# A change to a kernel

A Trainium2 kernel in raw Bass. Each change is traced through the code before it is run; then its result is given, and at the end why.

## The inputs

From the reference program:

~~~python
D_MODEL = 1024
BATCH = 1
SEQ = 512
DEPTH = 1
D_MIX = D_MODEL
ATTN_WIDTH = D_MIX // 2
SSM_WIDTH = D_MIX - ATTN_WIDTH
QK_NOPE_DIM = 128
QK_ROPE_DIM = 64
V_HEAD_DIM = 128
N_ATTN_HEADS = ATTN_WIDTH // V_HEAD_DIM
Q_RANK = D_MODEL // 4
KV_RANK = D_MODEL // 8
ROPE_THETA = 10000.0
Q_BLOCK = 128
SSM_GROUP_CH = 16
SSM_GROUPS = SSM_WIDTH // SSM_GROUP_CH
SSM_STATE = 64
DT_MIN = 1e-3
DT_MAX = 1e-1
EPS = 1e-6
SPLITS = (Q_RANK, KV_RANK, QK_ROPE_DIM, ATTN_WIDTH, SSM_WIDTH, SSM_WIDTH)
D_IN = sum(SPLITS)
DEPTH_2 = 2
HEAD_DIM = 64
N_NSA_HEADS = 8
N_NSA_KV = 2
NSA_GROUP = N_NSA_HEADS // N_NSA_KV
N_FOX_HEADS = 8
MIX_WIDTH = (N_NSA_HEADS + N_FOX_HEADS) * HEAD_DIM
N_BRANCH = 3
CMP_LEN = 32
CMP_STRIDE = 16
CMP_HIDDEN = 256
SEL_BLOCK = 64
SEL_TOPK = 16
WINDOW = 512
SEL_Q_BLOCK = 32
ROPE_THETA_2 = 500000.0
ROPE_DIMS = HEAD_DIM // 4
D_FF = 4 * D_MODEL
NORM_EPS = 1e-6
NEG_INF = -1e30
FORCED_SCORE = 1e4
NSA_Q_COLS = N_NSA_HEADS * HEAD_DIM
def setup_inputs(seed=0):
    out = dict(first_inputs(seed))
    for name, value in second_inputs(seed + 1).items():
        if name != "x":
            out[name + "_2"] = value
    return out
def setup_inputs(seed=0):
    import zlib
    import numpy as np
    out = dict(_drawn_inputs(seed))
    spreads = {}
    factors = {'s5_lam_re': 200.0,
     'b_glu': 8.0,
     'b_nsa_gate_2': 36.326,
     'cmp_pos_k_2': 8.0,
     'cmp_b1_k_2': 64.0,
     'cmp_b2_k_2': 200.0,
     'cmp_b1_v_2': 8.0,
     'cmp_b2_v_2': 6.528,
     's5_lam_im': 24.896,
     's5_log_dt': 26.168,
     's5_b_re': 34.376,
     's5_b_im': 34.432,
     's5_c_re': 34.008,
     's5_c_im': 34.472}
    for name, (base, spread) in spreads.items():
        noise = np.random.default_rng([zlib.crc32(name.encode()), seed]).standard_normal(out[name].shape)
        drawn = base * np.exp(spread * noise) if base else spread * noise
        out[name] = __import__('jax').numpy.asarray(drawn.astype(out[name].dtype))
    for name, factor in factors.items():
        out[name] = (out[name] * factor).astype(out[name].dtype)
    return out
~~~

## The kernel

This version passes the check below. Parts that the changes do not touch are left out, as marked.

~~~python
from contextlib import ExitStack
from collections import namedtuple
import numpy as np
import concourse.bass as bass
from concourse import mybir
F32 = mybir.dt.float32
F32R = mybir.dt.float32r
I32 = mybir.dt.int32
ALU = mybir.AluOpType
ACT = mybir.ActivationFunctionType
AX_X = mybir.AxisListType.X
P = 128
SEQ = 512
D = 1024
T = SEQ // P
KD = D // P
EPS = 1e-6
Q_RANK, KV_RANK, ROPE1 = 256, 128, 64
H1, NOPE, VD = 4, 128, 128
WIDE = 512
G, CH, ST = 32, 16, 64
L = 8
NC = SEQ // L
NQ, GQ = 4, 8
SCALE1 = float(NOPE + ROPE1) ** -0.5
# ... lines 26 to 28 left out
CMP_LEN, CMP_STRIDE, CMP_HID = 32, 16, 256
NCMP = (SEQ - CMP_LEN) // CMP_STRIDE + 1
# ... lines 31 to 39 left out
NS = 8
# ... lines 41 to 47 left out
    half = HD // 4 // 2
# ... lines 49 to 55 left out
def swap_matrix(block, half, sign=1.0):
# ... lines 57 to 62 left out
def constants():
# ... lines 64 to 66 left out
    tok = np.arange(SEQ).reshape(T, P).T
# ... lines 68 to 90 left out
        self.free = []
# ... lines 92 to 101 stand in the diff
PI2_A = 6.28125
PI2_B = float(np.float32(int((TWO_PI - PI2_A) * 2 ** 22) / 2 ** 22))
# ... lines 104 to 109 left out
def one_units(a, unit, colblock, quad, t_blocks, sem):
# ... lines 111 to 113 left out
    quad("gs", [((0, 512), t_blocks(w, (c_gs, c_gs + 512)))], sem.gs_ps, T)
    quad("za", [((0, 448), t_blocks(w, (c_q, 448)))], sem.za_ps, T)
    quad("ga", [((0, 512), t_blocks(w, (c_ga, c_ga + 512)))], sem.ga_ps, T)
# ... lines 117 to 121 left out
    unit("uq", 4, pieces, sem.rq_ps, 2)
    unit("ukv", 1, [(None, a["w_ukv"][0])], sem.v1_ps, T)
    quad("glu", [((0, 512), t_blocks(a["w_glu"][0], (0, 512)))], sem.glu_ps, T)
    for half in range(2):
        quad(f"wo{half}", [((0, 512), t_blocks(a["w_out"][0], (512 * half, 512 * half + 512)))], sem.out_ps, 6 + 2 * half)
def build(nc, a, out, first=True, second=True):
# ... lines 128 to 140 left out
    with ExitStack() as ctx:
        sem = namedtuple("Semaphores", names)(*[ctx.enter_context(nc.semaphore("s_" + n)) for n in names])
# ... lines 143 to 146 left out
        psum = ctx.enter_context(nc.psum_tensor("ps", [P, 8, 512], F32))
        ps = [psum[:, b, :] for b in range(8)]
        X = sb("X", T, D)
        at_HT = nc.sbuf_base
        HT = sb("HT", KD, SEQ)
        at_WR = nc.sbuf_base
        WR = sb("WR", NS, 1024)
        ident, swap2 = sb("ident", P), sb("swap2", P)
# ... lines 155 to 170 left out
        BIGW = 28672
        at_BIG = nc.sbuf_base
        BIG = sb("BIG", BIGW)
        def parts(name, byte, *free):
            return nc.alloc_sbuf_tensor_at(name, [P, *free], F32R, offset=byte)
        HT_R, WR_R = parts("HT_R", at_HT, KD, SEQ), parts("WR_R", at_WR, NS, 1024)
        def carve(at, *shape):
            n = int(np.prod(shape))
            assert at + n <= BIGW, (at, n)
            v = BIG[:, at:at + n]
            if len(shape) == 2:
                v = v.rearrange("p (a b) -> p a b", b=shape[1])
            if len(shape) == 3:
                v = v.rearrange("p (a b c) -> p a b c", b=shape[1], c=shape[2])
            return v
# ... lines 186 to 190 left out
        Y = carve(8192, T, D)
# ... lines 192 to 203 left out
        HL_MIX = [carve(17408, KD, SEQ), parts("HL_MIX", at_BIG + 4 * 17408, KD, SEQ)]
# ... lines 205 to 213 left out
        R_PRE1, R_QN, R_KVN, R_AO, R_SO = 0, 8, 10, 11, 15
# ... lines 215 to 283 left out
        def block_of(name, pe, width=P):
            return arrived(pe, name).rearrange("p (k c) -> p k c", c=width)
# ... lines 286 to 338 left out
        def product(out_, w, x, start, stop):
            nc.tensor.matmul(out_, w[0], x[0], start=start, stop=False)
            nc.tensor.matmul(out_, w[0], x[1], start=False, stop=False)
            return nc.tensor.matmul(out_, w[1], x[0], start=False, stop=stop)
# ... lines 343 to 373 left out
        def norm_evacuate_one(engine, queue, t, half):
            i = 2 * t + half
            queue.wait_ge(sem.xT, i + 1)
            for k in range(4):
                src = ps[norm_bank(0, t, half)][:, P * k:P * k + P].rearrange("p (c i) -> p i c", i=L)
                dst = HT[:, 4 * half + k, :].rearrange("p (i c) -> p i c", i=L)[:, :, t * (P // L):(t + 1) * (P // L)]
# ... lines 380 to 408 left out
        MIX_ORDER = ((0, 0), (1, 0), (0, 1), (1, 1), (2, 0), (3, 0), (2, 1), (3, 1))
        MLP_ORDER = tuple((t, half) for half in range(2) for t in range(T))
        def in_bank(t, half):
            return 4 * (1 - half) + t
# ... lines 413 to 418 left out
        def post_square(act, w, e, ready):
# ... lines 420 to 425 left out
            nc.scalar.activation(junk2, ps[post_bank(w, t, half)][:], ACT.Square,
                                 accum_out=pss[:, t, half:half + 1]).then_inc(sem.post_sq, 1)
# ... lines 428 to 525 left out
        if first:
            GA, GS = carve(0, T, WIDE), carve(2048, T, WIDE)
            ZT = carve(4096, 4, SEQ)
            YP = carve(6144, T, WIDE)
            ZN = postg[:].rearrange("p (a n) -> p a n", a=2)
# ... lines 531 to 536 left out
            TMP = BIG[:, 17664:17664 + 1152]
# ... lines 538 to 543 left out
            CN = carve(25472, 4, P)
# ... lines 545 to 551 stand in the diff
            LDT = BIG[:, 28176:28240]
            CRE, CIM = BIG[:, 28240:28304], BIG[:, 28304:28368]
            DT_ = BIG[0:CH, 28368:28400]
# ... lines 555 to 561 stand in the diff
            PR1, PT1 = carve(18432, 2, SEQ), carve(19456, 2, SEQ)
# ... lines 563 to 569 stand in the diff
            col = sb("col", 8)
            rows1 = sb("rows1", P, parts=R_NORM)
            swap1, turn = sb("swap1", P), sb("turn", P)
            ass, ams, ars = sb("ass", 2, T), sb("ams", T), sb("ars", 2, T)
        def one_params_dma(act):
            for i, n in enumerate(("s5_lam_re", "s5_lam_im")):
# ... lines 576 to 578 left out
            act.dma_start(LDT, a["s5_log_dt"].rearrange("a d g -> a (d g)").to_broadcast([P, DG])).then_inc(sem.par_in, 16)
            for dst, n in ((col, "c_col"), (swap1, "c_swap1"), (turn, "c_turn")):
                act.dma_start(dst[:], a[n]).then_inc(sem.par_in, 16)
            act.dma_start(DROW, a["s5_d"][0].rearrange("(g h) -> g h", h=CH)).then_inc(sem.par_in, 16)
        def one_bc_dma(act, q):
            if q:
                act.wait_ge(sem.b_bar, q)
                act.wait_ge(sem.cT_ps, q)
            gs_ = slice(GQ * q, GQ * q + GQ)
            for d in range(2):
                re, im = (a[n][0, d, gs_].rearrange("g p h -> p g h") for n in ("s5_b_re", "s5_b_im"))
                for dst, parts in ((B1_, (re, im)), (B2_, (im, re))):
                    for o in range(2):
                        act.dma_start(dst[ST * o:ST * o + ST, GQ * d:GQ * d + GQ, :], parts[o]).then_inc(sem.bc_in, 16)
                re, im = (a[n][0, d, gs_].rearrange("g h p -> (g h) p") for n in ("s5_c_re", "s5_c_im"))
                for order, parts in enumerate(((re, im), (im, re))):
# ... lines 595 to 600 stand in the diff
            pe.wait_ge(sem.hT, 8)
            pe.wait_ge(sem.par_in, N_PAR)
            for i in range(2):
                nc.tensor.transpose(ps[6][:, DG * i:DG * i + DG], LAM[:, i, :], ident[0:DG, 0:DG])
            nc.tensor.transpose(ps[6][0:CH, P:P + G], DROW, ident[0:G, 0:G]).then_inc(sem.par_ps, 1)
            def natural(name, bank, m, width, done, k_from=0, k_to=KD):
                wv = block_of(name, pe, 512)
                for k in range(k_from, k_to):
                    last = nc.tensor.matmul(ps[bank][:, 0:width], HT[:, k, P * m:P * m + P], wv[:, k, 0:width],
                                            start=(k == 0), stop=(k == KD - 1))
# ... lines 611 to 638 stand in the diff
            turn_rows(pe)
            pe.wait_ge(sem.u_sb, T)
            for b in range(4):
                for g in range(8):
                    last = nc.tensor.transpose(ps[b][:, NC * g:NC * g + NC], U8[:, 8 * b + g, :], ident[0:NC, 0:NC])
                last.then_inc(sem.uT_ps, 1)
            pe.wait_ge(sem.par_exp, 1)
            gs(0)
# ... lines 647 to 653 left out
            gs(1, 6, 7)
            s5_pe_taps(pe, 0, 1)
            gs(1, 7, 8)
            s5_pe_minus_i(pe, 0, 1, 0)
            s5_pe_minus_i(pe, 0, 1, 1)
            gs(2)
            s5_pe_outputs(pe, 0)
            s5_pe_front(pe, 1, 0)
# ... lines 662 to 720 stand in the diff
            mix_pe(pe)
        def s5_pe_c(pe, q):
# ... lines 723 to 725 left out
            for j in range(4):
                last = nc.tensor.transpose(ps[5][:, P * j:P * j + P], CN[:, j, :], ident[:])
# ... lines 728 to 795 left out
        def glu_pe(pe):
            pe.wait_ge(sem.ge, 1)
            for m in range(T):
                pe.wait_ge(sem.v1, m + 1)
                for k in range(4):
                    last = nc.tensor.transpose(ps[m][:, P * k:P * k + P], YG[:, m, P * k:P * k + P], ident[:])
                last.then_inc(sem.geT_ps, 1)
            wv = block_of("glu", pe, 512)
            for m in range(T):
                pe.wait_ge(sem.geT, m + 1)
                if m == 0:
                    pe.wait_ge(sem.rq, 2)
                    pe.wait_ge(sem.rope_done, 3)
# ... lines 809 to 814 stand in the diff
            for h in range(H1):
# ... lines 816 to 820 left out
                last.then_inc(sem.qn_ps, 1)
            for r in range(2):
                for k in range(2):
                    c = 768 * k + 512 + P * r
                    last = nc.tensor.matmul(ps[4 + r][:], wq[:, c:c + P], ZT[:, k, :], start=(k == 0), stop=(k == 1))
# ... lines 826 to 864 stand in the diff
                    if w == 0:
# ... lines 866 to 868 left out
                        pe.wait_ge(sem.a_pT, w - 1)
# ... lines 870 to 875 stand in the diff
                    pe.wait_ge(sem.a_pT, w + 1)
                    if m == 0 and h >= 2:
                        pe.wait_ge(sem.a_o, h - 1)
                    for b in range(T):
                        last = nc.tensor.matmul(ps[5 + h % 2][:, P * m:P * m + P], PT1[:, w % 2, P * b:P * b + P],
# ... lines 881 to 909 stand in the diff
        def reduce_angle(x, t1, t2):
            dve_link(TS(t1, x, 1.0 / TWO_PI, ROUND, ALU.mult, ALU.add))
            dve_link(TS(t1, t1, ROUND, None, ALU.subtract))
            for part in (PI2_A, PI2_B, PI2_C):
                dve_link(nc.vector.scalar_tensor_tensor(x, t1, -part, x, ALU.mult, ALU.add))
            dve_link(TS(t1, x, PI_SAFE, -PI_SAFE, ALU.min, ALU.max))
            dve_link(TS(t2, t1, -1.0, None, ALU.mult))
# ... lines 917 to 925 left out
        def one_params(dve):
# ... lines 927 to 936 left out
            dve.wait_ge(sem.trig, 2)
# ... lines 938 to 1048 left out
        def s5_main(dve, q):
# ... lines 1050 to 1071 left out
            for d in range(2):
# ... lines 1073 to 1076 left out
                TT2(flat(SV, d), flat(SV, d), ps[2 + d][:], ALU.subtract).then_inc(sem.turned, 1)
                dve.wait_ge(sem.turned, 4 * q + d + 3)
            nc.vector.tensor_copy(DK[:, 0, 0:1], DK[:, 0, 0:1]).then_inc(sem.state, 1)
        def s5_outputs(act, q):
            for b in range(2):
                act.wait_ge(sem.yT_ps, 2 * q + b + 1)
                src = ps[4 - 2 * b][0:NC, :].rearrange("p (g m i n) -> p i m g n", g=4, m=T, i=2)
                for i in range(2):
                    c = CH * (GQ * q + 4 * b)
                    dst = YP[NC * i:NC * i + NC, :, c:c + 4 * CH].rearrange("p m (g n) -> p m g n", g=4)
                    last = nc.scalar.activation(dst, src[:, i, :, :, :], ACT.Copy)
                last.then_inc(sem.yp, 1)
        def one_dve(dve):
# ... lines 1090 to 1100 left out
            for q in range(NQ):
                s5_main(dve, q)
                if q + 1 < NQ:
# ... lines 1104 to 1128 stand in the diff
                TT2(GTMP[:, m % 2, :], ps[4 + m][:], BGLU, ALU.add).then_inc(sem.glu_x, 1)
# ... lines 1130 to 1139 stand in the diff
                    if u >= 4:
                        dve.wait_ge(sem.a_exp, u - 3)
                    nc.vector.tensor_reduce(mn[:, u % 4:u % 4 + 1], ps[u % 3][:], AX_X, ALU.min).then_inc(sem.a_min, 1)
                z = u - 2
                if 0 <= z < NU1:
                    dve.wait_ge(sem.a_pT_ps, z + 1)
# ... lines 1146 to 1151 stand in the diff
                    dve.wait_ge(sem.a_exp, z + 1)
                    r = rg[:, h % 3, 0:4]
                    dve_link(nc.vector.reciprocal(r, rs[:, 4 * h:4 * h + 4]))
# ... lines 1155 to 1175 stand in the diff
            dve.wait_ge(sem.glu_s, m + 1)
            TT2(YG[:, m, :], YG[:, m, :], GTMP[:, m % 2, :], ALU.mult).then_inc(sem.glu_y, 1)
        def one_act(act, post_gain):
# ... lines 1179 to 1186 left out
            for k in range(NK):
                nc.scalar.activation(EA[:, k, :], ER, ACT.Exp, scale=float(k)).then_inc(sem.amp, 1)
            act.wait_ge(sem.par_exp, 2)
            nc.scalar.activation(SN, T1, ACT.Sin).then_inc(sem.trig, 1)
            nc.scalar.activation(CS_, T2, ACT.Sin).then_inc(sem.trig, 1)
            for m in range(T):
                act.wait_ge(sem.u_ps, m + 1)
                for i in range(2):
                    dst = U8[:, :, CH * (2 * m + i):CH * (2 * m + i) + CH]
# ... lines 1196 to 1229 left out
            def outputs(q):
                act.wait_ge(sem.y_ps, q + 1)
# ... lines 1232 to 1244 stand in the diff
                nc.scalar.activation(JUNK_Z[:, 0:128], src[:, 256:384], ACT.Square, accum_out=zss[:, 1:2]).then_inc(sem.za_sq, 1)
                act.wait_ge(sem.za_sq, m + 1)
                if m >= 2:
                    act.wait_ge(sem.znT_ps, m - 1)
                nc.scalar.activation(z[:, 384:448], src[:, 384:448], ACT.Copy)
                nc.scalar.activation(z[:, 448:512], src[:, 384:448], ACT.Copy)
                act.wait_ge(sem.za_rstd, m + 1)
                nc.scalar.activation(z[:, 0:256], src[:, 0:256], ACT.Copy, scale=zrs[:, m, 0:1])
# ... lines 1253 to 1259 stand in the diff
                last.then_inc(sem.znT, 1)
            turned_c(0)
            for b in range(4):
                act.wait_ge(sem.uT_ps, b + 1)
                nc.scalar.activation(UT[:, 8 * b:8 * b + 8, :], ps[b][:].rearrange("p (g c) -> p g c", g=8), ACT.Copy).then_inc(sem.uT, 1)
            weights_turned(0, 0)
            gs(0)
# ... lines 1267 to 1270 left out
            gs(1)
            toeplitz(0)
            gs(2)
            outputs(0)
            weights_turned(1, 0)
            turned_c(1)
# ... lines 1277 to 1355 stand in the diff
        def one_pool(pool):
            for t in range(T):
                norm_rstd(pool, 0, t)
            def za(m):
                pool.wait_ge(sem.za_sq, m + 1)
                pool_link(nc.gpsimd.tensor_scalar(zms[:, 0:1], zss[:, 0:1], 1.0 / Q_RANK, EPS, ALU.mult, ALU.add))
                pool_link(nc.gpsimd.tensor_scalar(zms[:, 1:2], zss[:, 1:2], 1.0 / KV_RANK, EPS, ALU.mult, ALU.add))
                nc.gpsimd.tensor_tensor(zrs[:, m, :], zms, neghalf[:, 0:2], ALU.pow).then_inc(sem.za_rstd, 1)
            for m in range(T):
                za(m)
            for o in range(2):
                for m in range(T):
                    pool.wait_ge(sem.mixer_sq, T * o + m + 1)
                    pool_link(nc.gpsimd.tensor_scalar(ams[:, m:m + 1], ass[:, o, m:m + 1], 1.0 / WIDE, EPS, ALU.mult, ALU.add))
                    nc.gpsimd.tensor_tensor(ars[:, o, m:m + 1], ams[:, m:m + 1], neghalf[:, 0:1], ALU.pow).then_inc(sem.mixer_rstd, 1)
# ... lines 1371 to 1377 left out
        def q_of(kind, h, t):
            tok = slice(P * t, P * t + P)
# ... lines 1380 to 1394 left out
        def two_pe(pe, l):
# ... lines 1396 to 1406 left out
            def natural(n, t, name, width):
                bank_free(n)
                for k in range(KD):
                    w = split(pe, l, (0 if name == "n1" else 12) + k // 2)
                    if name != "n1":
                        w = [v.rearrange("p (k c) -> p k c", c=512) for v in w]
                    x = [v[:, k, P * t:P * t + P] for v in (HT_R, HL_IN[1])]
                    last = product(proj_bank(n)[:, 0:width], x, [v[:, k % 2, :] for v in w], k == 0, k == KD - 1)
                last.then_inc(sem.proj, 1)
# ... lines 1416 to 1425 left out
            def hidden(i):
# ... lines 1427 to 1429 left out
                wv = block_of(f"w1{'kv'[i]}_{l}", pe, CMP_HID)
# ... lines 1431 to 1777 left out
        def two_dve(dve, l):
# ... lines 1779 to 1891 left out
            def mixed_rows(group):
                dve.wait_ge(sem.o_ps, NU2 * l + last_unit(group) + 1)
                dst, src = HL_MIX[0][:, group, :], o_bank(group)[:]
# ... lines 1895 to 1949 left out
        def add_outputs(dve, l, g, half, tiles):
            if g:
                dve.wait_ge(sem.mlp_sum, mlp_count(l, g - 1, half))
            for t in tiles:
                dve.wait_ge(sem.down, down_count(l, g, half, t if (g, half) == LAST_HALF else FG // 2 - 1))
                bank, y = ps[down_bank(g, half) + t][:], Y[:, t, 512 * half:512 * half + 512]
# ... lines 1956 to 2034 left out
        vectors1, vectors2 = [], []
# ... lines 2036 to 2043 left out
        small = [(swap2[:], a["c_swap2"]), (tri[:], a["c_tri"]), (cos2[:], a["c_cos2"]), (sin2[:], a["c_sin2"]),
                 (cmask[:], a["c_cmask"].rearrange("p (t n) -> p t n", t=T)), (valid[:], a["c_valid"])]
        for l in range(DEPTH):
            small += [(gbias[:, l, :], a["b_nsa_gate_2"][l:l + 1, :].to_broadcast([P, NGATE])),
                      (b2v[:, l, :], a["cmp_b2_v_2"][l:l + 1, :].to_broadcast([P, HD])),
# ... lines 2049 to 2055 stand in the diff
            nc.tensor.transpose(ps[4][:, 0:ROWS], rows[:], ident[:]).then_inc(sem.cols_ps, 1)
        def copy_cols(dve):
# ... lines 2058 to 2064 left out
        def load_small(queue):
            queue.wait_ge(sem.rows_in, N_ROWS1)
# ... lines 2067 to 2071 left out
            for dst, src in small:
                queue.dma_start(dst, src).then_inc(sem.small_in, 16)
        block = ctx.enter_context(nc.Block())
        @block.sync
        def _(sp):
            for t in range(T):
                sp.dma_start(X[:, t, :], a["x"][P * t:P * t + P, :]).then_inc(x_in[t], 16)
            if first:
                one_params_dma(sp)
            for u in units:
# ... lines 2082 to 2091 stand in the diff
                for where, src in u.pieces:
                    dst = slots(u)
                    if where is not None:
                        width = 512 if u.slots == 4 else P
                    if where is not None and where[0] == "q":
                        _, c, h, n = where
                        dst = dst[:, c:c + h * n].rearrange("p (h n) -> p h n", h=h)
                    elif where is not None:
                        dst = dst.rearrange("p (k c) -> p k c", c=width)[:, 0:src.shape[1], where[0]:where[0] + where[1]]
                    elif len(src.shape) == 3:
                        dst = dst.rearrange("p (k c) -> p k c", c=src.shape[2])[:, 0:src.shape[1], :]
                    else:
                        dst = dst[:, 0:src.shape[1]]
                    sp.dma_start(dst, src).then_inc(wring[u.slot], 16)
            sp.wait_ge(sem.out_done, 16 * T)
# ... lines 2107 to 2194 left out
~~~

## The check

Each version is built for the chip and then run in the instruction-level simulator with its race detector on. The run must end, and the outputs must be finite and agree with the reference within bounds. A version can fail by a data race, a semaphore race, a deadlock, NaN or inf, wrong values, a read of memory that it has not written, or a refusal by the build. The simulator fills memory that was never written with NaN and refuses most reads of bytes that still belong to an earlier tile. The race detector takes semaphore waits and drains, with what follows from them, as order. Queue order serves between TensorE's matmuls and transposes, except in the row-tile case below; on another engine it does not order a compute instruction's write after an earlier compute instruction's read, whatever the distance. It also counts as data races, when nothing orders them, two engines on one PSUM bank and 32-partition quadrant, reads included; two matmuls from different row tiles of one tiling mode into one bank and quadrant; and two Pool instructions in which different Q7 cores both read or both write the same 16 partitions, the cores being counted from each operand's start partition. A wait on an engine's compute instruction covers its earlier compute instructions. Most reads of SBUF or PSUM bytes last written under another tensor's name are refused, padding included.

## Change 1, to the kernel above

~~~diff
--- before.py
+++ after.py
@@ -92,10 +92,10 @@
 ONE_SEMS = (
     "par_in par_ps par dt_e par_exp amp "
     "u_ps u_sb uT_ps uT gs_ps gs za_ps za_sq za_rstd zn znT_ps znT ga_ps ga "
-    "pos_in angle trig rope_ps rope_done "
+    "bglu_in angle trig rope_ps rope_done "
     "bc_in cT_ps cT b_bar m1 m1T_ps w1T m3 tap_ps tap_sb taps toep st_ps st_sb turn_ps turned state y_ps y_sb yT_ps yp "
     "ge geT_ps geT glu_ps glu_x glu_s glu_y mixer_sq mixer_rstd ssm_o "
-    "qn_ps qn rq_ps rq kn_ps kn v1_ps v1 "
+    "qn_ps score_hi rq_ps rq kn_ps score_lo v1_ps v1 "
     "a_s_ps a_min a_exp a_pT_ps a_pT a_o_ps a_o at_o "
     "m1ix_ps m1ix").split()
 TWO_PI = 2 * np.pi
@@ -545,7 +545,6 @@
             AR, AI = carve(25984, NK, DG), carve(26560, NK, DG)
             WP = BIG[:, 27136:27136 + 2 * 6 * DG].rearrange("p (a n g) -> p a n g", a=2, n=6)
             YS = BIG[:, 8192:8192 + 512]
-            TMP_P = BIG[:, 8704:8704 + 512]
             LAM = BIG[0:DG, 27904:28160].rearrange("p (a n) -> p a n", a=2)
             DROW = BIG[0:G, 28160:28176]
             PA = BIG[:, 19840:22144].rearrange("p (n g) -> p n g", g=DG)
@@ -555,7 +554,11 @@
             DK = BIG[0:CH, 28400:28528].rearrange("p (g n) -> p g n", g=GQ)
             DECAY = BIG[:, 28528:28592]
             zss, zms, zrs = BIG[:, 28592:28594], BIG[:, 28594:28596], BIG[:, 28596:28604].rearrange("p (t n) -> p t n", n=2)
-            QN, KN = carve(8192, H1, SEQ), carve(10240, H1, SEQ)
+            QN_R, KN_R = parts("QN_R", at_BIG + 4 * 8192, H1, SEQ), parts("KN_R", at_BIG + 4 * 10240, H1, SEQ)
+            QN_LO, KN_LO01, KN_LO23 = HT_R[:, 0:H1, :], parts("KN_LO01", at_BIG + 4 * 4096, 2, SEQ), parts("KN_LO23", at_BIG + 4 * 7168, 2, SEQ)
+            KN_LO = KN_LO01[:, 0, :], KN_LO01[:, 1, :], KN_LO23[:, 0, :], KN_LO23[:, 1, :]
+            QS = parts("QS", at_BIG + 4 * 26112, H1, SEQ)
+            KR_HL = parts("KR_HL", at_BIG + 4 * 6144, 2, SEQ)
             QR, V1 = carve(12288, 2, SEQ), carve(13312, T, WIDE)
             COS1, SIN1 = BIG[:, 15360:15872], BIG[:, 15872:16384]
             O1 = carve(16384, T, WIDE)
@@ -563,7 +566,7 @@
             YG, GT_ = carve(20480, T, WIDE), carve(22528, 4, SEQ)
             GTMP, BGLU = carve(24576, 2, WIDE), BIG[:, 25600:26112]
             ANG, ROT = carve(26112, 2, SEQ), carve(27136, 2, SEQ)
-            POS = BIG[:, 24576:25088].bitcast(I32)
+            POS = BIG[:, 8704:8704 + 512].bitcast(I32)
             JUNK1 = BIG[:, 28160:28672]
             KRT = ZT[:, 3, :]
             JUNK_Z = hidr[:].rearrange("p a b c d -> p (a b c d)")[:, 0:256]
@@ -595,6 +598,7 @@
                     for o in range(2):
                         act.dma_start(CN[:, 2 * order + d, ST * o:ST * o + ST], parts[o]).then_inc(sem.bc_in, 16)
         N_BC, N_PAR = 16 * 2 * 8, 16 * 9
+        BANK_GS, BANK_ZA, BANK_GA = (6, 7, 6, 6), (6, 7, 7, 6), (7, 6, 7, 6)
         def one_pe(pe):
             for t in range(T):
                 norm_transpose(pe, 0, t)
@@ -611,28 +615,24 @@
                 if k_to == KD:
                     last.then_inc(done, 1)
             def gs(m, k_from=0, k_to=KD):
-                if m >= 2 and k_from == 0:
-                    pe.wait_ge(sem.gs, m - 1)
-                natural("gs", 6 + m % 2, m, 512, sem.gs_ps, k_from, k_to)
+                if k_from == 0 and m == 2:
+                    pe.wait_ge(sem.gs, 1)
+                if k_from == 0 and m == 3:
+                    pe.wait_ge(sem.znT, 1)
+                natural("gs", BANK_GS[m], m, 512, sem.gs_ps, k_from, k_to)
             def za(m, k_from=0, k_to=KD):
                 if k_from == 0:
-                    if m < 2:
-                        pe.wait_ge(sem.gs, m + 3)
-                    else:
-                        pe.wait_ge(sem.znT, m - 1)
-                natural("za", 6 + m % 2, m, 448, sem.za_ps, k_from, k_to)
+                    pe.wait_ge(*((sem.gs, 3), (sem.gs, 2), (sem.znT, 2), (sem.gs, 4))[m])
+                natural("za", BANK_ZA[m], m, 448, sem.za_ps, k_from, k_to)
             def zT(m):
                 pe.wait_ge(sem.zn, m + 1)
                 for k in range(4):
-                    last = nc.tensor.transpose(ps[6 + m % 2][:, P * k:P * k + P], ZN[:, m % 2, P * k:P * k + P], ident[:])
+                    last = nc.tensor.transpose(ps[BANK_ZA[m]][:, P * k:P * k + P], ZN[:, m % 2, P * k:P * k + P], ident[:])
                 last.then_inc(sem.znT_ps, 1)
             def ga(m, k_from=0, k_to=KD):
                 if k_from == 0:
-                    if m < 2:
-                        pe.wait_ge(sem.znT, m + 3)
-                    else:
-                        pe.wait_ge(sem.ga, m - 1)
-                natural("ga", 6 + m % 2, m, 512, sem.ga_ps, k_from, k_to)
+                    pe.wait_ge(*((sem.znT, 3), (sem.znT, 4), (sem.ga, 1), (sem.ga, 2))[m])
+                natural("ga", BANK_GA[m], m, 512, sem.ga_ps, k_from, k_to)
             for m in range(T):
                 natural("u", m, m, 512, sem.u_ps)
             s5_pe_c(pe, 0)
@@ -662,59 +662,61 @@
             s5_pe_c(pe, 1)
             s5_pe_front(pe, 1, 1)
             s5_pe_turn(pe, 0)
-            gs(3, 0, 2)
+            za(0, 0, 4)
             s5_pe_states(pe, 1)
-            gs(3, 2, 8)
-            za(0, 0, 4)
+            za(0, 4, 8)
+            za(1, 0, 4)
             s5_pe_taps(pe, 1, 0)
-            za(0, 4, 5)
+            za(1, 4, 5)
             s5_pe_taps(pe, 1, 1)
-            za(0, 5, 6)
+            zT(0)
+            za(1, 5, 6)
             s5_pe_minus_i(pe, 1, 1, 0)
             s5_pe_minus_i(pe, 1, 1, 1)
-            za(0, 6, 8)
-            za(1, 0, 6)
+            za(1, 6, 8)
+            gs(3, 0, 6)
             s5_pe_outputs(pe, 1)
             s5_pe_front(pe, 2, 0)
             s5_pe_c(pe, 2)
             s5_pe_front(pe, 2, 1)
             s5_pe_turn(pe, 1)
-            za(1, 6, 8)
-            zT(0)
+            gs(3, 6, 8)
+            zT(1)
+            za(2, 0, 2)
             s5_pe_states(pe, 2)
-            za(2)
-            zT(1)
-            za(3, 0, 1)
+            za(2, 2, 8)
+            za(3, 0, 2)
             s5_pe_taps(pe, 2, 0)
-            za(3, 1, 2)
+            za(3, 2, 3)
             s5_pe_taps(pe, 2, 1)
-            za(3, 2, 3)
+            zT(2)
+            za(3, 3, 4)
             s5_pe_minus_i(pe, 2, 1, 0)
             s5_pe_minus_i(pe, 2, 1, 1)
-            za(3, 3, 8)
-            zT(2)
-            ga(0, 0, 2)
+            za(3, 4, 8)
+            ga(0, 0, 4)
             s5_pe_outputs(pe, 2)
             s5_pe_front(pe, 3, 0)
             s5_pe_c(pe, 3)
             s5_pe_front(pe, 3, 1)
             s5_pe_turn(pe, 2)
-            ga(0, 2, 4)
+            ga(0, 4, 8)
             zT(3)
             s5_pe_states(pe, 3)
-            ga(0, 4, 8)
-            ga(1, 0, 6)
+            ga(1)
+            ga(2, 0, 2)
             s5_pe_taps(pe, 3, 0)
-            ga(1, 6, 7)
+            ga(2, 2, 3)
             s5_pe_taps(pe, 3, 1)
-            ga(1, 7, 8)
+            ga(2, 3, 4)
             s5_pe_minus_i(pe, 3, 1, 0)
             s5_pe_minus_i(pe, 3, 1, 1)
-            ga(2)
+            ga(2, 4, 8)
+            ga(3, 0, 4)
             s5_pe_outputs(pe, 3)
-            ga(3, 0, 2)
+            ga(3, 4, 6)
             s5_pe_turn(pe, 3)
-            ga(3, 2, 8)
+            ga(3, 6, 8)
             latent_pe(pe)
             glu_pe(pe)
             attention_pe(pe)
@@ -809,6 +811,7 @@
                 for k in range(4):
                     last = nc.tensor.matmul(ps[4 + m][:], GT_[:, k, P * m:P * m + P], wv[:, k, :], start=(k == 0), stop=(k == 3))
                 last.then_inc(sem.glu_ps, 1)
+        ROPE_BANK = (6, 7, 4)
         def latent_pe(pe):
             wq = arrived(pe, "uq")
             pe.wait_ge(sem.turned, 4 * NQ)
@@ -826,39 +829,36 @@
                 last.then_inc(sem.rq_ps, 1)
             wk = arrived(pe, "ukv")
             for h in range(H1):
-                pe.wait_ge(sem.qn, h + 1)
+                pe.wait_ge(sem.score_lo, h + 1)
                 nc.tensor.matmul(ps[h][:], wk[:, 256 * h:256 * h + P], ZT[:, 2, :], start=True, stop=True).then_inc(sem.kn_ps, 1)
             for r in range(3):
-                b = 6 + r % 2
                 if r == 0:
                     pe.wait_ge(sem.ga, T)
                 else:
                     pe.wait_ge(sem.rq, r)
-                if r == 2:
-                    pe.wait_ge(sem.rope_done, 1)
-                nc.tensor.matmul(ps[b][:], swap1[:], KRT if r == 0 else QR[:, r - 1, :], start=True, stop=True)\
+                nc.tensor.matmul(ps[ROPE_BANK[r]][:], swap1[:], KRT if r == 0 else QR[:, r - 1, :], start=True, stop=True)\
                     .then_inc(sem.rope_ps, 1)
             wvv = wk.rearrange("p (h c) -> p h c", h=H1)[:, :, NOPE:NOPE + VD]
             for m in range(T):
-                pe.wait_ge(sem.kn, m + 1)
+                pe.wait_ge(sem.score_lo, H1 + m + 1)
                 nc.tensor.matmul(ps[m][:], ZT[:, 2, P * m:P * m + P], wvv, start=True, stop=True).then_inc(sem.v1_ps, 1)
         NU1 = H1 * T
+        SSM_TURN, SSM_COPY = (9, 11, 13, 15), (10, 12, 14, 16)
+        AT_BANK = (2, 3, 7, 6)
         def attention_pe(pe):
             pe.wait_ge(sem.geT, T)
             pe.wait_ge(sem.v1, T)
-            pe.wait_ge(sem.rope_done, 3)
-            pe.wait_ge(sem.rq, 2)
-            pe.wait_ge(sem.qn, H1)
-            pe.wait_ge(sem.kn, H1)
+            pe.wait_ge(sem.score_lo, 2 * H1 + 1 + H1)
             for u in range(NU1 + 4):
                 if u < NU1:
                     h, m = u // T, u % T
                     if u >= 3:
                         pe.wait_ge(sem.a_exp, u - 2)
                     tok = slice(P * m, P * m + P)
-                    nc.tensor.matmul(ps[u % 3][:], QN[:, h, tok], KN[:, h, :], start=True, stop=False)
+                    product(ps[u % 3][:], [QN_R[:, h, tok], QN_LO[:, h, tok]], [KN_R[:, h, :], KN_LO[h]], True, False)
                     o = 64 * (h % 2)
-                    nc.tensor.matmul(ps[u % 3][:], QR[o:o + 64, h // 2, tok], KRT[o:o + 64, :], start=False, stop=True)\
+                    nc.tensor.matmul(ps[u % 3][:], QS[:, h, tok], KR_HL[:, 0, :], start=False, stop=False)
+                    nc.tensor.matmul(ps[u % 3][:], QS[o:o + 64, h, tok], KR_HL[o:o + 64, 1, :], start=False, stop=True)\
                         .then_inc(sem.a_s_ps, 1)
                 w = u - 2
                 if 0 <= w < NU1:
@@ -870,6 +870,14 @@
                     for b in range(T):
                         last = nc.tensor.transpose(ps[3 + w % 2][:, P * b:P * b + P], PR1[:, w % 2, P * b:P * b + P], ident[:])
                     last.then_inc(sem.a_pT_ps, 1)
+                if u in SSM_TURN:
+                    m = SSM_TURN.index(u)
+                    pe.wait_ge(sem.ssm_o, m + 1)
+                    if m:
+                        pe.wait_ge(sem.m1ix, m)
+                    for k in range(4):
+                        last = nc.tensor.transpose(ps[7][:, P * k:P * k + P], YG[:, m, P * k:P * k + P], ident[:])
+                    last.then_inc(sem.m1ix_ps, 1)
                 w = u - 3
                 if 0 <= w < NU1:
                     h, m = w // T, w % T
@@ -881,29 +889,32 @@
                                                 V1[:, b, P * h:P * h + P], start=(b == 0), stop=(b == T - 1))
                     last.then_inc(sem.a_o_ps, 1)
         def mix_pe(pe):
-            for i in range(8):
-                m = i % 4
-                if i < 4:
-                    pe.wait_ge(sem.ssm_o, m + 1)
-                    src = YG[:, m, :]
-                else:
-                    pe.wait_ge(sem.at_o, m + 1)
-                    src = O1[:, m, :]
-                if i == 0:
-                    pe.wait_ge(sem.a_o, H1)
+            def half_product(e, k0):
+                t, half = MIX_ORDER[e]
+                wv = block_of(f"wo{half}", pe, 512)
+                for k in range(k0, k0 + 4):
+                    last = nc.tensor.matmul(ps[in_bank(t, half)][:], HT[:, k, P * t:P * t + P], wv[:, k, :],
+                                            start=(k == 4), stop=(k == 3))
+                return last
+            pe.wait_ge(sem.m1ix, 4)
+            half_product(0, 4)
+            pe.wait_ge(sem.a_o, H1 - 1)
+            half_product(1, 4)
+            for m in range(T):
+                pe.wait_ge(sem.at_o, m + 1)
                 for k in range(4):
-                    last = nc.tensor.transpose(ps[i][:, P * k:P * k + P], src[:, P * k:P * k + P], ident[:])
+                    last = nc.tensor.transpose(ps[AT_BANK[m]][:, P * k:P * k + P], O1[:, m, P * k:P * k + P], ident[:])
                 last.then_inc(sem.m1ix_ps, 1)
+            half_product(2, 4)
+            half_product(3, 4)
             pe.wait_ge(sem.m1ix, 8)
-            for e, (t, half) in enumerate(MIX_ORDER):
-                wv = block_of(f"wo{half}", pe, 512)
-                for k in range(KD):
-                    last = nc.tensor.matmul(ps[in_bank(t, half)][:], HT[:, k, P * t:P * t + P], wv[:, k, :],
-                                            start=(k == 0), stop=(k == KD - 1))
-                last.then_inc(sem.out_ps, 1)
-                if e == 4:
+            for e in range(8):
+                if e >= 4:
+                    half_product(e, 4)
+                half_product(e, 0).then_inc(sem.out_ps, 1)
+                if e == 5:
                     norm_transpose(pe, 1, 0)
-                if e == 5:
+                if e == 6:
                     norm_transpose(pe, 1, 1)
         TT2 = nc.vector.tensor_tensor
         TS = nc.vector.tensor_scalar
@@ -1104,25 +1115,47 @@
                     s5_weights(dve, q + 1)
                     s5_phases(dve, q + 1)
                     s5_taps_basis(dve, q + 1)
-            dve.wait_ge(sem.pos_in, 32)
+            dve.wait_ge(sem.small_in, N_SMALL)
             ang = ANG[:, 0, :]
             dve_link(nc.vector.tensor_copy(ANG[:, 1, :].rearrange("p (i c) -> p i c", i=L), POS.rearrange("p (c i) -> p i c", i=L)))
             dve_link(TS(ang, ANG[:, 1, :], col[:, 0:1], None, ALU.mult))
             reduce_angle(ang, ROT[:, 0, :], ROT[:, 1, :]).then_inc(sem.angle, 1)
+            for h in range(H1):
+                dve.wait_ge(sem.score_hi, h + 1)
+                nc.vector.scalar_tensor_tensor(QN_LO[:, h, :], ps[h][:], -SCALE1, QN_R[:, h, :].bitcast(F32), ALU.mult, ALU.subtract)\
+                    .then_inc(sem.score_lo, 1)
             dve.wait_ge(sem.trig, 4)
             TS(SIN1, SIN1, col[:, 1:2], None, ALU.mult).then_inc(sem.angle, 1)
             dve.wait_ge(sem.angle, 2)
+            for h in range(H1):
+                dve.wait_ge(sem.score_hi, H1 + h + 1)
+                TT2(KN_LO[h], ps[h][:], KN_R[:, h, :].bitcast(F32), ALU.subtract).then_inc(sem.score_lo, 1)
+            def rope_lo(r):
+                if r == 0:
+                    dve.wait_ge(sem.score_hi, 2 * H1 + 1)
+                    TT2(KR_HL[:, 1, :], KRT, KR_HL[:, 0, :].bitcast(F32), ALU.subtract).then_inc(sem.score_lo, 1)
+                    return
+                for i in range(2):
+                    h, half, other = 2 * r - 2 + i, slice(64 * i, 64 * i + 64), slice(64 - 64 * i, 128 - 64 * i)
+                    dve.wait_ge(sem.score_hi, 2 * H1 + 2 + h)
+                    TT2(QS[other, h, :], QR[half, r - 1, :], QS[half, h, :].bitcast(F32), ALU.subtract).then_inc(sem.score_lo, 1)
             for r in range(3):
                 raw = KRT if r == 0 else QR[:, r - 1, :]
-                b = 6 + r % 2
+                b = ROPE_BANK[r]
                 dve.wait_ge(sem.rope_ps, r + 1)
                 TT2(ROT[:, r % 2, :], raw, COS1, ALU.mult)
                 dve_link(TT2(ps[b][:], ps[b][:], SIN1, ALU.mult))
                 TT2(raw, ROT[:, r % 2, :], ps[b][:], ALU.add).then_inc(sem.rope_done, 1)
+                if r == 2:
+                    rope_lo(0)
+                    rope_lo(1)
+            rope_lo(2)
             for m in range(T):
                 dve.wait_ge(sem.geT_ps, m + 1)
                 nc.vector.tensor_copy(GT_[:, :, P * m:P * m + P], ps[m][:].rearrange("p (k n) -> p k n", k=4)).then_inc(sem.geT, 1)
             for m in range(T):
+                if m == 0:
+                    dve.wait_ge(sem.bglu_in, 16)
                 dve.wait_ge(sem.glu_ps, m + 1)
                 if m >= 2:
                     dve.wait_ge(sem.glu_y, m - 1)
@@ -1130,10 +1163,6 @@
                 if m >= 1:
                     glu_gate(dve, m - 1)
             glu_gate(dve, T - 1)
-            for m in range(T):
-                dve.wait_ge(sem.mixer_rstd, m + 1)
-                nc.vector.scalar_tensor_tensor(YG[:, m, :], YG[:, m, :], ars[:, 0, m:m + 1], GS[:, m, :], ALU.mult, ALU.mult)\
-                    .then_inc(sem.ssm_o, 1)
             for u in range(NU1 + 4):
                 if u < NU1:
                     dve.wait_ge(sem.a_s_ps, u + 1)
@@ -1146,6 +1175,13 @@
                     if z >= 2:
                         dve.wait_ge(sem.a_o_ps, z - 1)
                     nc.vector.tensor_copy(PT1[:, z % 2, :], ps[3 + z % 2][:]).then_inc(sem.a_pT, 1)
+                if 4 <= u < 4 + T:
+                    m = u - 4
+                    dve.wait_ge(sem.mixer_rstd, m + 1)
+                    nc.vector.scalar_tensor_tensor(YG[:, m, :], YG[:, m, :], ars[:, 0, m:m + 1], GS[:, m, :], ALU.mult, ALU.mult)\
+                        .then_inc(sem.ssm_o, 1)
+                if u in SSM_COPY:
+                    mix1_copy(dve, SSM_COPY.index(u), 7, R_SO, 4)
                 z = u - 4
                 if z >= 0 and z % 4 == 3:
                     h = z // 4
@@ -1155,21 +1191,21 @@
                     dve.wait_ge(sem.a_o_ps, z + 1)
                     for m in range(T):
                         last = TS(O1[:, m, P * h:P * h + P], ps[5 + h % 2][:, P * m:P * m + P], r[:, m:m + 1], None, ALU.mult)
-                    last.then_inc(sem.a_o, 1)
-            for m in range(T):
-                mix1_copy(dve, m, m, R_SO, 4)
+                        if m == T - 1 or h == H1 - 1:
+                            last.then_inc(sem.a_o, 1)
             for m in range(T):
                 dve.wait_ge(sem.mixer_rstd, T + m + 1)
                 nc.vector.scalar_tensor_tensor(O1[:, m, :], O1[:, m, :], ars[:, 1, m:m + 1], GA[:, m, :], ALU.mult, ALU.mult)\
                     .then_inc(sem.at_o, 1)
             for m in range(T):
-                mix1_copy(dve, 4 + m, m, R_AO, 0)
+                mix1_copy(dve, 4 + m, AT_BANK[m], R_AO, 0)
             mix_to_norm_dve(dve, 0, HL_IN, lambda i: None)
-        def mix1_copy(dve, i, m, row, k0):
+        def mix1_copy(dve, i, bank, row, k0):
+            m = i % T
             dve.wait_ge(sem.m1ix_ps, i + 1)
             dst = HT[:, k0:k0 + 4, :].rearrange("p k (c i) -> p k i c", i=L)[:, :, 2 * m:2 * m + 2, :]
             for k in range(4):
-                last = TS(dst[:, k, :, :], ps[i][:, P * k:P * k + P].rearrange("p (i c) -> p i c", i=2),
+                last = TS(dst[:, k, :, :], ps[bank][:, P * k:P * k + P].rearrange("p (i c) -> p i c", i=2),
                           cols[:, row + k:row + k + 1], None, ALU.mult)
             last.then_inc(sem.m1ix, 1)
         def glu_gate(dve, m):
@@ -1232,13 +1268,13 @@
                 nc.scalar.activation(YS, ps[5][:], ACT.Copy).then_inc(sem.y_sb, 1)
             def gs(m):
                 act.wait_ge(sem.gs_ps, m + 1)
-                nc.scalar.activation(GS[:, m, :], ps[6 + m % 2][:], ACT.Silu).then_inc(sem.gs, 1)
+                nc.scalar.activation(GS[:, m, :], ps[BANK_GS[m]][:], ACT.Silu).then_inc(sem.gs, 1)
             def ga(m):
                 act.wait_ge(sem.ga_ps, m + 1)
-                nc.scalar.activation(GA[:, m, :], ps[6 + m % 2][:], ACT.Silu).then_inc(sem.ga, 1)
+                nc.scalar.activation(GA[:, m, :], ps[BANK_GA[m]][:], ACT.Silu).then_inc(sem.ga, 1)
             def za(m):
                 act.wait_ge(sem.za_ps, m + 1)
-                src, z = ps[6 + m % 2], ZN[:, m % 2, :]
+                src, z = ps[BANK_ZA[m]], ZN[:, m % 2, :]
                 if m:
                     act.wait_ge(sem.za_rstd, m)
                 act_link(nc.scalar.activation(JUNK_Z[:, 0:256], src[:, 0:256], ACT.Square, accum_out=zss[:, 0:1]))
@@ -1253,7 +1289,7 @@
                 nc.scalar.activation(z[:, 256:384], src[:, 256:384], ACT.Copy, scale=zrs[:, m, 1:2]).then_inc(sem.zn, 1)
             def zT(m):
                 act.wait_ge(sem.znT_ps, m + 1)
-                src = ps[6 + m % 2]
+                src = ps[BANK_ZA[m]]
                 for k in range(4):
                     last = nc.scalar.activation(ZT[:, k, P * m:P * m + P], src[:, P * k:P * k + P], ACT.Copy,
                                                 scale=cols[:, R_QN + k:R_QN + k + 1] if k < 3 else 1.0)
@@ -1277,79 +1313,90 @@
             weights_turned(1, 1)
             s5_outputs(act, 0)
             states_out(1)
-            gs(3)
+            za(0)
             taps_out(1, 0)
             taps_out(1, 1)
+            zT(0)
             toeplitz(1)
-            za(0)
+            za(1)
             outputs(1)
             weights_turned(2, 0)
             turned_c(2)
             weights_turned(2, 1)
             s5_outputs(act, 1)
-            za(1)
-            zT(0)
+            gs(3)
+            zT(1)
             states_out(2)
             za(2)
-            zT(1)
             taps_out(2, 0)
             taps_out(2, 1)
+            zT(2)
             toeplitz(2)
             za(3)
-            zT(2)
             outputs(2)
             weights_turned(3, 0)
             turned_c(3)
             weights_turned(3, 1)
             s5_outputs(act, 2)
+            ga(0)
             zT(3)
             states_out(3)
-            ga(0)
             post_gain(0, a["post_norm_g"])
+            ga(1)
             taps_out(3, 0)
             taps_out(3, 1)
             toeplitz(3)
-            ga(1)
             ga(2)
             outputs(3)
             s5_outputs(act, 3)
             ga(3)
             act.wait_ge(sem.state, 3 * NQ)
-            act.dma_start(POS, a["positions"].to_broadcast([P, SEQ])).then_inc(sem.pos_in, 16)
-            act.dma_start(BGLU, a["b_glu"].to_broadcast([P, WIDE])).then_inc(sem.pos_in, 16)
+            act.dma_start(BGLU, a["b_glu"].to_broadcast([P, WIDE])).then_inc(sem.bglu_in, 16)
+            act.wait_ge(sem.angle, 1)
+            nc.scalar.activation(SIN1, ROT[:, 0, :], ACT.Sin).then_inc(sem.trig, 1)
+            nc.scalar.activation(COS1, ROT[:, 1, :], ACT.Sin).then_inc(sem.trig, 1)
             act.wait_ge(sem.yp, 2 * NQ)
             nc.scalar.activation(YG, YP, ACT.Gelu_apprx_tanh).then_inc(sem.ge, 1)
             for h in range(H1):
                 act.wait_ge(sem.qn_ps, h + 1)
-                nc.scalar.activation(QN[:, h, :], ps[h][:], ACT.Copy, scale=-SCALE1).then_inc(sem.qn, 1)
+                nc.scalar.activation(QN_R[:, h, :], ps[h][:], ACT.Copy, scale=-SCALE1).then_inc(sem.score_hi, 1)
             for r in range(2):
                 act.wait_ge(sem.rq_ps, r + 1)
                 nc.scalar.activation(QR[:, r, :], ps[4 + r][:], ACT.Copy, scale=-SCALE1).then_inc(sem.rq, 1)
-            act.wait_ge(sem.angle, 1)
-            nc.scalar.activation(SIN1, ROT[:, 0, :], ACT.Sin).then_inc(sem.trig, 1)
-            nc.scalar.activation(COS1, ROT[:, 1, :], ACT.Sin).then_inc(sem.trig, 1)
             for h in range(H1):
                 act.wait_ge(sem.kn_ps, h + 1)
-                nc.scalar.activation(KN[:, h, :], ps[h][:], ACT.Copy).then_inc(sem.kn, 1)
+                nc.scalar.activation(KN_R[:, h, :], ps[h][:], ACT.Copy).then_inc(sem.score_hi, 1)
+            def rope_hi(r):
+                act.wait_ge(sem.rope_done, r + 1)
+                if r == 0:
+                    nc.scalar.activation(KR_HL[:, 0, :], KRT, ACT.Copy).then_inc(sem.score_hi, 1)
+                    return
+                for i in range(2):
+                    half = slice(64 * i, 64 * i + 64)
+                    nc.scalar.activation(QS[half, 2 * r - 2 + i, :], QR[half, r - 1, :], ACT.Copy).then_inc(sem.score_hi, 1)
+            rope_hi(0)
+            rope_hi(1)
             for m in range(T):
                 act.wait_ge(sem.v1_ps, m + 1)
                 nc.scalar.activation(V1[:, m, :], ps[m][:], ACT.Copy).then_inc(sem.v1, 1)
+            rope_hi(2)
             for m in range(T):
                 act.wait_ge(sem.glu_x, m + 1)
                 nc.scalar.activation(GTMP[:, m % 2, :], GTMP[:, m % 2, :], ACT.Sigmoid).then_inc(sem.glu_s, 1)
-            for m in range(T):
-                act.wait_ge(sem.glu_y, m + 1)
-                if m:
-                    act.wait_ge(sem.mixer_sq, m)
-                nc.scalar.activation(JUNK1, YG[:, m, :], ACT.Square, accum_out=ass[:, 0, m:m + 1]).then_inc(sem.mixer_sq, 1)
             for u in range(NU1):
                 act.wait_ge(sem.a_min, u + 1)
                 if u >= 2:
                     act.wait_ge(sem.a_pT_ps, u - 1)
                 nc.scalar.activation(PR1[:, u % 2, :], ps[u % 3][:], ACT.Exp, bias=mn[:, u % 4:u % 4 + 1], scale=-1.0,
                                      accum_out=rs[:, u:u + 1]).then_inc(sem.a_exp, 1)
+                if 1 <= u <= T:
+                    m = u - 1
+                    act.wait_ge(sem.glu_y, m + 1)
+                    if m:
+                        act.wait_ge(sem.mixer_sq, m)
+                    nc.scalar.activation(JUNK1, YG[:, m, :], ACT.Square, accum_out=ass[:, 0, m:m + 1]).then_inc(sem.mixer_sq, 1)
             for m in range(T):
-                act.wait_ge(sem.a_o, H1)
+                act.wait_ge(sem.a_o, H1 + m)
                 act.wait_ge(sem.mixer_sq, T + m)
                 nc.scalar.activation(JUNK1, O1[:, m, :], ACT.Square, accum_out=ass[:, 1, m:m + 1]).then_inc(sem.mixer_sq, 1)
             mix_to_norm_act(act, 0, mixed(0), HL_IN, lambda i: split_hi(act, 0, i))
@@ -2049,7 +2096,7 @@
                       (w2k[:, l, :, 0:HD], a["cmp_w2_k_2"][l].rearrange("(j p) d -> p j d", p=P)),
                       (w2k[:, l, :, HD:P], a["cmp_w2_k_2"][l].rearrange("(j p) d -> p j d", p=P)),
                       (w2v[:, l, :, :], a["cmp_w2_v_2"][l].rearrange("(j p) d -> p j d", p=P))]
-        N_ROWS1, N_SMALL = 16 * len(vectors1), 16 * len(small)
+        N_ROWS1, N_SMALL = 16 * len(vectors1), 16 * len(small) + 16
         N_ROWS = N_ROWS1 + 16 * (len(vectors2) + 3)
         def turn_rows(pe):
             pe.wait_ge(sem.rows_in, N_ROWS)
@@ -2082,10 +2129,11 @@
                 if u.name == "za":
                     one_bc_dma(sp, 0)
                     load_small(sp)
+                    sp.dma_start(POS, a["positions"].to_broadcast([P, SEQ])).then_inc(sem.small_in, 16)
+                    one_bc_dma(sp, 1)
                 if u.name == "ga":
-                    one_bc_dma(sp, 1)
+                    one_bc_dma(sp, 2)
                 if u.name == "uq":
-                    one_bc_dma(sp, 2)
                     one_bc_dma(sp, 3)
                 for s, n in u.free:
                     sp.wait_ge(s, n)
~~~

### Trace

1. The hunks, in order.
 - Semaphore names: pos_in becomes bglu_in; qn and kn become score_hi and score_lo.
 - TMP_P goes; POS moves to BIG 8704..9216.
 - QN and KN become float32r hi parts plus lo parts: QN_LO over HT[0:4], KN_LO01 at 4096, KN_LO23 at 7168, KR_HL at 6144, QS at 26112..28160.
 - The gs/za/ga projections get bank tables over banks 6 and 7 and a new PE order; the ACT order follows.
 - Rope r=2 goes to bank 4 and loses a wait.
 - Attention scores become five matmuls. SSM transposes go into the attention loop on bank 7.
 - Mixing is split into half products; AT_BANK is (2,3,7,6).
 - DVE, ACT and SP code follows; N_SMALL grows by 16; one_bc_dma moves earlier.

2. Banks 6 and 7. Does any reuse precede the read of the former content?
 - Bank 6: gs0; gs2 (gs>=1); za0 (gs>=3); zT0 (zn 1); gs3 (znT 1); za3 (gs 4); zT3 (zn 4); ga1 (znT 4); ga3 (ga 2).
 - Bank 7: gs1; za1 (gs 2); zT1 (zn 2); za2 (znT 2); zT2 (zn 3); ga0 (znT 3); ga2 (ga 1).
 - Each wait is on the ACT read of the last occupant. No transpose falls inside an open group of its own bank: zT(0) on 6 is between pieces of za1 on 7, and zT(2) on 7 is between pieces of za3 on 6.

3. PE against ACT: a cycle?
 - PE zT(0) needs zn 1. ACT runs `za(0)` before `taps_out(1, 0)`, and PE has finished za0 before taps(1,0).
 - PE `gs(3, 0, 6)` needs znT 1, which ACT gives before toeplitz(1).
 - PE `za(2, 0, 2)` needs znT 2; ACT does gs(3), zT(1) before states_out(2).
 - PE ga(1) needs znT 4, which ACT gives before states_out(3). PE ga(3,0,4) needs ga 2, and ACT ga(1) precedes its taps. No cycle.

4. SP. `one_bc_dma(sp, 1)` now blocks before the za weights, on b_bar 1 and cT_ps 1. PE reaches s5_pe_c(0) right after u, so za is not needed. At "ga" it waits for cT_ps 2, given by s5_pe_c(1), before any za matmul; the wait for the gs slots comes afterwards. At "uq" cT_ps 3 comes from s5_pe_c(2), before gs(3,6,8). The b_bar producer is left out; the PE front of the same q, which uses the result, also precedes these points.

5. POS and small_in. The DMA increments small_in by 16 and N_SMALL adds 16, so only the full total passes. DVE waits for it, then reads POS. ACT overwrites those bytes as QN_R[1] only after `act.wait_ge(sem.angle, 1)`. YS at 8192 is read by PE before the qn matmuls. Other users of 8704 would be in left-out lines; none is printed.

6. ANG and ROT are now written without pos_in, which used to follow ACT's state wait. Are earlier DVE reads of AR, AI and WP ordered? s5_main ends with `dve.wait_ge(sem.turned, 4 * q + d + 3)`, at q=3, d=1 the value 16, which covers DVE's earlier instructions. PE's transposes also read LAM, at 27904 inside ROT, and then raise par_ps; any other earlier readers of those bytes are not printed.

7. The new lo and hi bytes.
 - QN_LO over HT: the last HT reader is PE ga(3), before qn_ps; DVE waits on score_hi, which ACT gives after qn_ps.
 - KN_LO01 over ZT[0:2]: rq matmuls precede kn on PE.
 - KN_LO23 and KR_HL over YP: the gelu precedes score_hi on ACT for DVE's writes. For ACT's own KR_HL write, rope_done 1 follows rope_ps, which follows PE waits on score_lo, which follow score_hi after the gelu. Ordered.
 - QS over ANG and ROT: h 0,1 lie on ANG, done; h 2,3 lie on ROT and are written after rope_done 3.
 - Names: every float32r view is read under the name that wrote it; mix1_copy rewrites all of HT[0:4] under HT before PE reads it.

8. Counts. score_hi: QN 1..4, KN 5..8, KR 9, QS 10..13; DVE waits 2*H1+1=9 and 10..13. score_lo: 4, 8, 9, 11, 13; attention waits 13. ACT's rope_hi(2) comes after the v1 copies, which need v1_ps, which needs score_lo 8, already given by DVE before its rope loop. No cycle.

9. The rope wait that was dropped. ROT[:, 0] is rewritten at r=2 after its read at r=0, both on DVE. Does anything but queue order hold them? The r=1 trip has `dve_link(TT2(ps[b][:]...))`; its result is read by the very next line, so the link is used as a wait on that instruction, and a wait covers DVE's earlier ones. Bank 4 at r=2 follows rq 2, the ACT read; glu writes bank 4 only after rope_done 3.

10. Operands and mathematics. The QS hi half and lo half sit on opposite 64 partitions; KRT is duplicated by the two 64-column copies in za, so the 128-row matmul gives (hi+lo)*k_hi and the 64-row one hi*k_lo. QN_LO = -S*ps - QN_R has the right sign. DVE's two SBUF inputs share a start partition. The 64-row tiles of one score bank are separated by a_exp.

11. SSM in attention. DVE makes ssm_o at u=4..7; ACT squares after exp 1..4; PE transposes at 9,11,13,15 and DVE copies at 10,12,14,16. At PE u=11, m1ix 1 needs DVE u=10, which needs a_s_ps 11 and a_pT_ps 9, both from PE u=10. The last copy at u=16 needs a_pT_ps 15 from PE u=16 and m1ix_ps 4 from u=15. HT[4:8] is free, since QN_LO takes only 0:4. Bank 7's former glu read is covered by ssm_o.

12. Mixing. Bank 4: PE waited a_pT 16. Bank 5: head 2, a_o>=3, and a_o counts 3 plus 4 for the last head; ACT waits 4..7, matching. The AT banks 2,3,7,6 follow at_o, after every DVE read and a_exp 16. Half products open banks 4,5,0,1 with start at k=4 and end at k=3; banks 6,7,2,3 follow m1ix 8. out_ps reaches 6 at e=5, the last use of wo0. norm_transpose moves later; its banks are left out.

13. Weighing: no fault was found. The riskiest new access is the ROT and QS reuse around the removed rope_done wait; the dve_link of trip r=1 and `act.wait_ge(sem.rope_done, r + 1)` close it. Some risk stays in left-out users of BIG 8704 and 26112. The forecast is a pass.

Verdict before the run: it passes the check (chance of passing: 80 in 100).

### Result

The version passed the check. It also gave the right result on a Trainium2 chip.

## Why change 1 passed

A near version failed with a data race:

~~~text
RaceCondition: Single-core race (core 0)
READ(BIG) without proper synchronization with prior op WRITE(BIG) that updates s_pos_in to 16, but this READ only waited on s_pos_in >= 0. The prior op is SDMA packets on HWDGE queue of Activation (qActDynamicHW) engines 0,1,2,3,4,5,6,7,8,9,10,11,12,13,14,15 (#39 on engine 0).
Prior Instruction I-2091 : ACT DMACopy wait:S[s_state]>=12 out=[dt.float32@BIG_set+25600:[[28672, 128], [1, 512]]] in=[dt.float32@in_b_glu_set:[[0, 128], [1, 512]]] queue=qActDynamicHW mode=Copy oob_is_err=True cce_op=AluOpType.bypass single_packet=False ant_dge_precooked=True  update:S[s_pos_in]+=16
[cut]
~~~

From that version to this one:

~~~diff
--- before.py
+++ after.py
@@ -93,5 +93,5 @@
     "par_in par_ps par dt_e par_exp amp "
     "u_ps u_sb uT_ps uT gs_ps gs za_ps za_sq za_rstd zn znT_ps znT ga_ps ga "
-    "pos_in angle trig rope_ps rope_done "
+    "bglu_in angle trig rope_ps rope_done "
     "bc_in cT_ps cT b_bar m1 m1T_ps w1T m3 tap_ps tap_sb taps toep st_ps st_sb turn_ps turned state y_ps y_sb yT_ps yp "
     "ge geT_ps geT glu_ps glu_x glu_s glu_y mixer_sq mixer_rstd ssm_o "
@@ -1116,5 +1116,5 @@
                     s5_phases(dve, q + 1)
                     s5_taps_basis(dve, q + 1)
-            dve.wait_ge(sem.small_in, N_SMALL + 16)
+            dve.wait_ge(sem.small_in, N_SMALL)
             ang = ANG[:, 0, :]
             dve_link(nc.vector.tensor_copy(ANG[:, 1, :].rearrange("p (i c) -> p i c", i=L), POS.rearrange("p (c i) -> p i c", i=L)))
@@ -1155,4 +1155,6 @@
                 nc.vector.tensor_copy(GT_[:, :, P * m:P * m + P], ps[m][:].rearrange("p (k n) -> p k n", k=4)).then_inc(sem.geT, 1)
             for m in range(T):
+                if m == 0:
+                    dve.wait_ge(sem.bglu_in, 16)
                 dve.wait_ge(sem.glu_ps, m + 1)
                 if m >= 2:
@@ -1350,5 +1352,5 @@
             ga(3)
             act.wait_ge(sem.state, 3 * NQ)
-            act.dma_start(BGLU, a["b_glu"].to_broadcast([P, WIDE])).then_inc(sem.pos_in, 16)
+            act.dma_start(BGLU, a["b_glu"].to_broadcast([P, WIDE])).then_inc(sem.bglu_in, 16)
             act.wait_ge(sem.angle, 1)
             nc.scalar.activation(SIN1, ROT[:, 0, :], ACT.Sin).then_inc(sem.trig, 1)
@@ -2095,5 +2097,5 @@
                       (w2k[:, l, :, HD:P], a["cmp_w2_k_2"][l].rearrange("(j p) d -> p j d", p=P)),
                       (w2v[:, l, :, :], a["cmp_w2_v_2"][l].rearrange("(j p) d -> p j d", p=P))]
-        N_ROWS1, N_SMALL = 16 * len(vectors1), 16 * len(small)
+        N_ROWS1, N_SMALL = 16 * len(vectors1), 16 * len(small) + 16
         N_ROWS = N_ROWS1 + 16 * (len(vectors2) + 3)
         def turn_rows(pe):
~~~

The likeliest place to break was the read of BGLU in `TT2(GTMP[:, m % 2, :], ps[4 + m][:], BGLU, ALU.add)`. The kernel before the change loaded positions and the GLU bias on one semaphore, and `dve.wait_ge(sem.pos_in, 32)` ordered both ahead of every later VectorE read. Change 1 moves the positions load to SP under `small_in`, so that wait goes, and the bias load needs its own. It has one: the DMA ends with `.then_inc(sem.bglu_in, 16)`, and before the first trip VectorE runs `dve.wait_ge(sem.bglu_in, 16)`.

The near version raised `pos_in` by 16 on the bias DMA but had no such wait. Its message names I-2091, the write of 512 floats per partition at `BIG_set+25600`, which is BGLU, and a READ that "only waited on s_pos_in >= 0". The reader is cut off; likely it is the add above. The near version's `N_SMALL + 16` and this version's enlarged `N_SMALL` give the positions wait the same value, so those lines do not explain the race.

The deciding rule is in the DMA skill page: of the values of a DMA's semaphore, only the full increment (16 for the bias load) means that all its data has landed; in the message the READ had waited on none of it. The version also ran correctly on the chip.

The trace in hindsight. One remark is false: step 5 says that no other user of 8704 is printed, but `Y = carve(8192, T, D)` spans 8192..12288 and `add_outputs` uses Y; it did no harm here. The pass was reached without the check that mattered most. Step 1 lists "pos_in becomes bglu_in" and step 6 notes that the pos_in wait is gone, but no step follows the other buffer that wait protected: BGLU, its DMA and its read in the GLU add. Step 13 names ROT and QS as the riskiest access instead. Steps 4, 5, 6 and 12 rest partly on left-out lines (the b_bar producer, other users of 8704 and 26112, the norm banks), and step 9 infers what `dve_link` does from its use. The pass settles those doubts for the simulator; the correct chip result is one observed run.

To carry over. When a change splits two DMA loads that shared one semaphore and removes the joint wait, list every buffer that wait covered and find, for each, a wait for the load's full increment (on a semaphore that several loads share, for the full total) before its first read.
